# A change to a kernel

A Trainium2 kernel in raw Bass. Each change is traced through the code before it is run; then its result is given, and at the end why.

## The inputs

From the reference program:

~~~python
D_MODEL = 1024
BATCH = 1
SEQ = 512
DEPTH = 2
HEAD_DIM = 64
FOX_HEADS = 6
DIFF_HEADS = 4
DIFF_QK_DIM = 32
DIFF_V_DIM = 64
DSA_HEADS = 6
DSA_KV_DIM = 64
IDX_HEADS = 4
IDX_DIM = 64
DSA_TOPK = 256
ROPE_THETA = 500000.0
ROPE_FRACTION = 4
Q_BLOCK = 128
NORM_EPS = 1e-6
FFN_HIDDEN = -(-8 * D_MODEL // (3 * 256)) * 256
MIX_WIDTH = FOX_HEADS * HEAD_DIM + DIFF_HEADS * DIFF_V_DIM + DSA_HEADS * HEAD_DIM
SPLIT_SIZES = (
    FOX_HEADS * HEAD_DIM,
    FOX_HEADS * HEAD_DIM,
    FOX_HEADS * HEAD_DIM,
    FOX_HEADS,
    DIFF_HEADS * 2 * DIFF_QK_DIM,
    DIFF_HEADS * 2 * DIFF_QK_DIM,
    DIFF_HEADS * DIFF_V_DIM,
    DSA_HEADS * HEAD_DIM,
    DSA_KV_DIM,
    DSA_KV_DIM,
    IDX_HEADS * IDX_DIM,
    IDX_DIM,
    IDX_HEADS,
)
IN_WIDTH = sum(SPLIT_SIZES)
GRID_W = 64
CTX_LEN = 256
ROPE_THETA_2 = 10000.0
A_HEADS = 8
A_KV_HEADS = 2
A_WINDOW = 128
A_BLOCK = 128
B_HEADS = 8
B_Q_LORA = 384
B_KV_LORA = 256
B_NOPE = 64
B_ROPE = 32
B_V = 64
B_BLOCK = 128
def setup_inputs(seed=0):
    out = dict(first_inputs(seed))
    for name, value in second_inputs(seed + 1).items():
        if name != "x":
            out[name + "_2"] = value
    return out
def setup_inputs(seed=0):
    import zlib
    import numpy as np
    out = dict(_drawn_inputs(seed))
    spreads = {}
    factors = {'attn_norm': 4.018,
     'fox_qn': 8.0,
     'fox_kn': 8.0,
     'diff_qn': 8.0,
     'diff_kn': 8.0,
     'diff_lk1': 4.837,
     'diff_lq2': 2.741,
     'diff_subln': 8.0,
     'dsa_qn': 8.0,
     'dsa_kn': 8.0,
     'ffn_norm': 4.813,
     'ctx_2': 3.185,
     'ada_b_2': 8.0,
     'norm_g_2': 8.0,
     'a_sink_2': 8.0,
     'b_q_norm_g_2': 8.0,
     'b_w_uq_2': 5.306,
     'b_kv_norm_g_2': 8.0,
     'c_rpb_2': 8.0}
    for name, (base, spread) in spreads.items():
        noise = np.random.default_rng([zlib.crc32(name.encode()), seed]).standard_normal(out[name].shape)
        drawn = base * np.exp(spread * noise) if base else spread * noise
        out[name] = __import__('jax').numpy.asarray(drawn.astype(out[name].dtype))
    for name, factor in factors.items():
        out[name] = (out[name] * factor).astype(out[name].dtype)
    return out
~~~

## The kernel

This version passes the check below. Parts that the changes do not touch are left out, as marked.

~~~python
from contextlib import ExitStack
import numpy as np
import concourse.bass as bass
from concourse import mybir
F32 = mybir.dt.float32
F32R = mybir.dt.float32r
ALU = mybir.AluOpType
ACT = mybir.ActivationFunctionType
AX = mybir.AxisListType
ds = bass.ds
P = 128
DM = 1024
KD = DM // P
S = 512
# ... lines 15 to 24 left out
FH, DH, SH, IH = 6, 4, 6, 4
# ... lines 26 to 70 left out
    before, after, free = np.where(j >= i, 0, NEG), np.where(j <= i, 0, NEG), np.zeros((P, P))
# ... lines 72 to 108 left out
    def then_inc(self, *a):
        return self
class Chain:
    def __init__(self, sem):
        self.sem, self.n = sem, 1
    def step(self, ins):
        self.n = self.n + 1
        return ins.then_inc(self.sem, 1)
    def wait(self, e):
        if not (isinstance(self.n, int) and self.n == 1):
            e.wait_ge(self.sem, self.n)
# ... lines 120 to 129 left out
def build_program(nc, I, consts, out):
    ctx = ExitStack()
    with ctx:
# ... lines 133 to 150 left out
        stat = fixed("stat", [P, 24])
# ... lines 152 to 161 left out
        R = X0 + KD * S * 4
# ... lines 163 to 215 left out
        class Scratch:
            def __init__(self, tag, staged_at, rest, blocks=12, width=96):
# ... lines 218 to 222 left out
                self.probs_t = [at(f"probs_t{tag}{i}", [P, 6 * P], F32, rest + 18432 + 3072 * i) for i in range(2)]
# ... lines 224 to 229 left out
        ps = ctx.enter_context(nc.psum_tensor("ps", [P, 8, 512], F32))
# ... lines 231 to 242 left out
        def semaphore(name):
            sems[name] = ctx.enter_context(nc.semaphore(name))
            return sems[name]
        class Signals:
            pass
        sig = Signals()
        sig.consts = semaphore("consts")
        sig.pad_done = semaphore("pad_done")
        sig.pad_store = semaphore("pad_store")
        sig.out_stored = semaphore("out_stored")
        sig.w_high_done = semaphore("w_high_done")
        sig.w_low_done = semaphore("w_low_done")
        sig.w_used = semaphore("w_used")
        sig.bank_done = semaphore("bank_done")
        sig.evac_act = semaphore("evac_act")
        sig.evac_vec = semaphore("evac_vec")
        sig.sq_ready = semaphore("sq_ready")
        sig.sum_step = semaphore("sum_step")
        sig.root_ready = semaphore("root_ready")
        sig.inv_ready = semaphore("inv_ready")
        sig.full_ready = semaphore("full_ready")
        sig.part_high = semaphore("part_high")
        sig.part_low = semaphore("part_low")
        sig.ctx_part = semaphore("ctx_part")
        sig.staged_ready = semaphore("staged_ready")
        sig.qk_bank = semaphore("qk_bank")
        sig.qk_ready = semaphore("qk_ready")
        sig.qk_low = semaphore("qk_low")
        sig.scores_ready = semaphore("scores_ready")
        sig.max_ready = semaphore("max_ready")
# ... lines 273 to 278 stand in the diff
        sig.prep_vec = semaphore("prep_vec")
        sig.prep_pe = semaphore("prep_pe")
        sig.turn_bank = semaphore("turn_bank")
        sig.turn_full = semaphore("turn_full")
        sig.turn_high = semaphore("turn_high")
        sig.turn_low = semaphore("turn_low")
        sig.z_store0 = semaphore("z_store0")
        sig.z_store1 = semaphore("z_store1")
        sig.z_load0 = semaphore("z_load0")
        sig.z_load1 = semaphore("z_load1")
        sig.silu_ready = semaphore("silu_ready")
        sig.prod_ready = semaphore("prod_ready")
        sig.bias_load0 = semaphore("bias_load0")
        sig.bias_load1 = semaphore("bias_load1")
        sig.bias_masked = semaphore("bias_masked")
        sig.pool_prep = semaphore("pool_prep")
        sig.mod_ready = semaphore("mod_ready")
        sig.ada_landed = semaphore("ada_landed")
        sig.ada_added = semaphore("ada_added")
        sig.ada_done = semaphore("ada_done")
        sig.ada_taken = semaphore("ada_taken")
        sig.cond_ready = semaphore("cond_ready")
        sig.x_turned = semaphore("x_turned")
        sig.x_copied = semaphore("x_copied")
        sig.idx_turned = semaphore("idx_turned")
        sig.idx_copied = semaphore("idx_copied")
        sig.idx_scores = semaphore("idx_scores")
        sig.idx_relu = semaphore("idx_relu")
        sig.idx_used = semaphore("idx_used")
        sig.combined = semaphore("combined")
# ... lines 309 to 313 left out
        def alone(e):
            e.sem_inc(stands_alone, 1)
# ... lines 316 to 324 left out
        def cut_high(e, B, j, size):
            e.wait_ge(landed[j % 2], B["pair"] * 16 + 16 * (j // 2 + 1))
            e.wait_ge(sig.w_used, B["piece"] + j + 1)
            e.activation(w_high[j % 2][:, 0:size], w_raw[j % 2][:, 0:size], ACT.Copy).then_inc(sig.w_high_done, 1)
# ... lines 329 to 334 left out
        def three(e, dst, wh, wl, hh, hl, stationary, start, stop):
            for a, (w, h) in enumerate(((wh, hh), (wh, hl), (wl, hh))):
                lhs, rhs = (w, h) if stationary == "w" else (h, w)
                mm = e.matmul(dst, lhs, rhs, start=start and a == 0, stop=stop and a == 2)
# ... lines 339 to 345 left out
        class Product(Stage):
# ... lines 347 to 372 left out
            def chunk(self, e, start, k, m):
                if self.paced and m == 0:
                    e.wait_ge(sig.part_low, start["part_low"] - KD + k + 1)
# ... lines 376 to 398 left out
            def cuts(self, e, B, i, odd, cut, ch=None):
# ... lines 400 to 403 left out
                last = isinstance(i, int) and i == self.groups - 1
# ... lines 405 to 420 left out
            def tensor(self, e, B, L, ch):
                start = B
                def body(e, B, i, odd):
                    k0 = self.k_at
                    for j, nk in enumerate(self.kts):
# ... lines 426 to 428 left out
                        first, last = j == 0, j == self.pieces - 1
                        for n, (b, m, t0, nt) in enumerate(self.order()):
# ... lines 431 to 434 left out
                            for kk in range(nk):
# ... lines 436 to 438 left out
                                if self.mode == "tok":
                                    mm = three(e, ps[:, b, 0:self.width], wh[:, kk, :], wl[:, kk, :],
                                               self.hi[:, k, cols], self.lo[:, k, cols], "h", st, sp)
                                else:
                                    n1 = min(nt, S)
                                    mm = three(e, ps[:, b, 0:n1], wh[:, kk, cols], wl[:, kk, cols],
                                               self.hi[:, k, t0:t0 + n1], self.lo[:, k, t0:t0 + n1], "w", st, sp)
                            if last and n < self.all_banks - 1:
                                mm.then_inc(sig.bank_done, 1)
                        mm.then_inc(sig.w_used, 1)
# ... lines 449 to 451 left out
        class InProduct(Product):
# ... lines 453 to 461 left out
            def sync(self, e, B, L, ch):
                def body(e, B, i, odd):
# ... lines 464 to 468 left out
                    e.wait_ge(sig.sq_ready, B["sq_ready"])
                    e.wait_ge(sig.ada_added, B["ada_added"])
                    e.dma_start(ada_w[:, :, 0:n * P], by_k(I["ada_w_2"], 0, KD, ds(i * (self.share * P), n * P), L)).then_inc(sig.ada_landed, 16)
                self.each(e, B, ch, body)
            def between(self, e, B, i, cut, ch):
# ... lines 474 to 477 left out
                for k in range(4 * cut, 4 * cut + 4):
                    for v in range(2):
# ... lines 480 to 484 left out
                        if k == KD - 1:
                            ins.then_inc(sig.ada_added, 1)
                        else:
                            ch.step(ins)
                    if k < KD - 1:
                        ch.wait(e)
            def more_tensor(self, e, B, L, i):
                e.wait_ge(sig.ada_added, B["ada_added"] + 2)
                e.wait_ge(sig.ada_taken, B["ada_taken"])
                for m in range(self.mod_tiles(i)):
                    for v in range(2):
                        mm = e.matmul(ps[:, 5, 2 * m + v:2 * m + v + 1], ada_acc[:, v, m * P:(m + 1) * P], ones[:, 0:1],
                                      start=True, stop=True)
                mm.then_inc(sig.ada_done, 1)
            def more_vector(self, e, B, L, i):
# ... lines 500 to 503 left out
                e.tensor_tensor(mod[:].rearrange("p l k v -> p (l k) v")[:, ds(at, n), :],
                                ps[:, 5, 0:2 * n].rearrange("p (k v) -> p k v", v=2),
                                cols[:, ds(at + VEC_AT["ada_b_2"], n)].unsqueeze(2).to_broadcast([P, n, 2]), ALU.add).then_inc(sig.ada_taken, 1)
# ... lines 507 to 541 left out
        class AddOut(Evac):
# ... lines 543 to 548 left out
            def vector(self, e, B, L, st, i, ch):
                for n, (b, m, t0, nt) in enumerate(st.order()):
# ... lines 551 to 556 left out
                    else:
                        g = mod[:, self.gate, 16 + k, (0 if t0 == 0 else 1):(1 if t0 == 0 else 2)]
                        e.scalar_tensor_tensor(out=x, in0=ps[:, b, 0:nt], scalar=g, in1=x, op0=ALU.mult, op1=ALU.add).then_inc(sig.evac_vec, 1)
# ... lines 560 to 579 left out
        class GateUp(Product):
# ... lines 581 to 591 left out
            def tensor(self, e, B, L, ch):
                start = B
                def body(e, B, i, odd):
                    for j in range(2):
                        need_piece(e, B, j)
                        wh, wl = (w[j][:, :].rearrange("p (k c) -> p k c", k=KD) for w in (w_high, w_low))
                        for m in range(2):
# ... lines 599 to 602 left out
                            for k in range(KD):
                                self.chunk(e, start, k, b)
                                mm = three(e, ps[:, b, :], wh[:, k, m * P:(m + 1) * P], wl[:, k, m * P:(m + 1) * P],
                                           self.hi[:, k, :], self.lo[:, k, :], "w", k == 0, k == KD - 1)
                            if m == 0:
                                mm.then_inc(sig.bank_done, 1)
                        mm.then_inc(sig.w_used, 1)
                self.each(e, B, ch, body)
        class GatedOut(Evac):
# ... lines 612 to 620 left out
            def scalar(self, e, B, L, st, i, ch):
                for m in range(2):
                    self.need(e, B, st, m)
                    e.wait_ge(sig.part_low, B["part_low"])
                    e.activation(gated[:, m, :], ps[:, m, :], ACT.Silu).then_inc(sig.silu_ready, 1)
                for m in range(2):
                    e.wait_ge(sig.prod_ready, B["prod_ready"] + m + 1)
                    e.activation(act_hi[:, ds(i * 2 + m, 1), :], gated[:, m:m + 1, :], ACT.Copy).then_inc(sig.part_high, 1)
            def vector(self, e, B, L, st, i, ch):
                for m in range(2):
                    e.wait_ge(sig.silu_ready, B["silu_ready"] + m + 1)
                    self.need(e, B, st, 2 + m)
                    e.tensor_tensor(gated[:, m, :], ps[:, 2 + m, :], gated[:, m, :], ALU.mult).then_inc(sig.prod_ready, 1)
                for m in range(2):
                    e.wait_ge(sig.part_high, B["part_high"] + m + 1)
                    e.tensor_tensor(act_lo[:, ds(i * 2 + m, 1), :], gated[:, m:m + 1, :],
                                        act_hi[:, ds(i * 2 + m, 1), :].bitcast(F32), ALU.subtract).then_inc(sig.part_low, 1)
        class WideProduct(Product):
# ... lines 639 to 687 left out
            def tensor(self, e, B, L, ch):
                last_pair = self.pieces // 2 - 1
                def body(e, B, p, k):
                    for j in range(2):
# ... lines 692 to 695 left out
                        first, last = p == 0 and j == 0, p == last_pair and j == 1
                        for m in range(KD):
                            for kk in range(nk):
                                rows_k = ds(k + kk, 1)
                                mm = three(e, ps[:, m, :], wh[:, kk, m * P:(m + 1) * P], wl[:, kk, m * P:(m + 1) * P],
# ... lines 701 to 703 left out
                            if last and m < KD - 1:
                                mm.then_inc(sig.bank_done, 1)
                        mm.then_inc(sig.w_used, 1)
                        k = k + nk
                self.pairs(e, B, ch, body)
        class Norm(Stage):
# ... lines 710 to 714 left out
            def scalar(self, e, B, L, ch):
                ns = self.ns
                for n, k in enumerate(self.chunks):
# ... lines 718 to 721 left out
                    ins.then_inc(sig.sq_ready, 1)
                e.wait_ge(sig.sum_step, B["sum_step"] + len(self.chunks))
                for si, (src, nt, t0, gain, shift) in enumerate(self.spans):
                    ins = e.activation(ns.root[:, t0:t0 + nt], ps[:, si, 0:nt], ACT.Sqrt, scale=1.0 / self.n, bias=eps_col[:, 0:1])
                ins.then_inc(sig.root_ready, 1)
                T = sum(s[1] for s in self.spans)
                for n, k in enumerate(self.chunks):
                    e.wait_ge(sig.full_ready, B["full_ready"] + n + 1)
                    e.activation(self.hi[:, self.k_at + n, 0:T], ns.full[:, n % 2, 0:T], ACT.Copy).then_inc(sig.part_high, 1)
            def tensor(self, e, B, L, ch):
                for n in range(len(self.chunks)):
                    e.wait_ge(sig.sq_ready, B["sq_ready"] + n + 1)
                    for si, (src, nt, t0, gain, shift) in enumerate(self.spans):
                        mm = e.matmul(ps[:, si, 0:nt], ones[:], self.ns.sq[:, n % 2, t0:t0 + nt], start=n == 0,
                                      stop=n == len(self.chunks) - 1)
                    mm.then_inc(sig.sum_step, 1)
            def vector(self, e, B, L, ch):
                ns = self.ns
                T = sum(s[1] for s in self.spans)
                e.wait_ge(sig.root_ready, B["root_ready"] + 1)
                e.reciprocal(ns.inv[:, 0:T], ns.root[:, 0:T]).then_inc(sig.inv_ready, 1)
                e.wait_ge(sig.inv_ready, B["inv_ready"] + 1)
                def full(n):
                    k = self.chunks[n]
                    if n >= 2:
                        e.wait_ge(sig.part_low, B["part_low"] + n - 1)
                    for src, nt, t0, gain, shift in self.spans:
                        ins = e.scalar_tensor_tensor(out=ns.full[:, n % 2, t0:t0 + nt], in0=src[:, k, :], scalar=gain(L, k),
                                                     in1=ns.inv[:, t0:t0 + nt], op0=ALU.mult, op1=ALU.mult)
                        if shift:
                            ch.step(ins)
                    if self.spans[0][4]:
                        ch.wait(e)
# ... lines 755 to 757 left out
                    ins.then_inc(sig.full_ready, 1)
                full(0)
                for n in range(len(self.chunks)):
                    if n + 1 < len(self.chunks):
                        full(n + 1)
                    e.wait_ge(sig.part_high, B["part_high"] + n + 1)
                    e.tensor_tensor(self.lo[:, self.k_at + n, 0:T], ns.full[:, n % 2, 0:T],
                                        self.hi[:, self.k_at + n, 0:T].bitcast(F32), ALU.subtract).then_inc(sig.part_low, 1)
        def backwards(a):
            return a.rearrange("p (r c) -> p r c", c=64)[:, :, ::-1]
        class Attention(Stage):
            def __init__(self, sc, width, nq, nk, tiles, runs, stage, value, store, scale, sink_of=None, bias=False, side=None, copies=1):
                self.sc, self.width, self.nq, self.nk, self.tiles, self.runs = sc, width, nq, nk, tiles, runs
                self.stage, self.value, self.store, self.scale, self.sink_of, self.bias = stage, value, store, scale, sink_of, bias
                self.side, self.copies, self.rows = side, copies, copies * width
                self.turned = "qk_ready" if copies == 1 else "qk_low"
                self.blocks = nq + nk
                self.chunks = [(a, min(a + 4, self.blocks)) for a in range(0, self.blocks, 4)]
                self.turns = [[(a, min(a + 4, len(t[1]))) for a in range(0, len(t[1]), 4)] for t in tiles]
                self.nturn = sum(len(t) for t in self.turns)
# ... lines 778 to 784 stand in the diff
                    self.per.update({"bias_load0": 32, "bias_load1": 32, "bias_masked": 2})
                self.npairs = sum(n for _, n, _ in runs)
                self.counts = {k: v * self.npairs for k, v in self.per.items()}
            def each(self, e, B, ch, body):
                done = 0
                for h0, n, extra in self.runs:
                    b0 = B.at(self.per, done)
                    last = done + n == self.npairs
                    looped = n - 1 if last else n
                    if looped == 1:
                        body(e, b0, h0, extra, False)
                    elif looped:
                        ch.loop(e, looped, lambda e, i: body(e, b0.at(self.per, i), h0 + i * 2, extra, False))
                    if last:
                        body(e, B.at(self.per, done + n - 1), h0 + 2 * (n - 1), extra, True)
                    done += n
            def step(self, s):
                return s // len(self.tiles), s % len(self.tiles)
            def turn_count(self, s):
                heads, t = self.step(s)
                return heads * self.nturn + sum(len(self.turns[x]) for x in range(t))
            def gpsimd(self, e, B, L, ch):
                nch, T = len(self.chunks), len(self.tiles)
                def body(e, B, h, extra, last):
                    for par in range(2):
                        e.wait_ge(sig.qk_bank, B["qk_bank"] + (par - 1) * nch)
                        alone(e)
                        ins = self.stage(e, self.sc.staged[par], h + par, extra, par)
# ... lines 813 to 815 left out
                    if self.bias:
                        for par in range(2):
                            e.wait_ge(sig.max_ready, B["max_ready"] + (par - 1) * T)
# ... lines 819 to 825 left out
            def tensor(self, e, B, L, ch):
                sc, w, nch, T = self.sc, self.rows, len(self.chunks), len(self.tiles)
                def turn_qk(e, B, par, c):
# ... lines 829 to 833 left out
                    alone(e)
                    for x in range(a, b):
                        mm = e.transpose(ps[0:w, 6, (x - a) * P:(x - a + 1) * P], sc.staged[par % 2][:, x, 0:w], ident)
                    mm.then_inc(sig.qk_bank, 1)
                def scores(e, B, s):
# ... lines 839 to 842 left out
                    e.wait_ge(sig.probs_ready, B["probs_ready"] + s - 1)
                    turned = sc.qk_t[par % 2] if self.copies == 1 else sc.qk_parts[par % 2]
                    q = turned[0:w, block * P:(block + 1) * P]
                    col = 0
                    while col < len(keys):
# ... lines 848 to 850 left out
                        kt = self.nq + keys[col]
                        bank = 2 * (s % 2) + col // 4
                        dst = ps[:, bank, (col % 4) * P:(col % 4 + run) * P]
                        mm = e.matmul(dst, q, turned[0:w, kt * P:(kt + run) * P], start=True, stop=self.copies != 2)
                        if self.copies == 2:
                            k_low = sc.k_low[par % 2][0:self.width, keys[col] * P:(keys[col] + run) * P]
                            mm = e.matmul(dst, turned[0:self.width, block * P:(block + 1) * P], k_low, start=False, stop=True)
                        col += run
                    mm.then_inc(sig.scores_ready, 1)
                def turn_probs(e, B, s):
                    par, t = self.step(s)
                    e.wait_ge(sig.probs_ready, B["probs_ready"] + s + 1)
                    n = self.turn_count(s)
                    for c, (a, b) in enumerate(self.turns[t]):
                        bank = 4 + (n + c) % 2
                        e.wait_ge(sig.turned_ready, B["turned_ready"] + n + c - 1)
                        for x in range(a, b):
                            mm = e.transpose(ps[:, bank, (x - a) * P:(x - a + 1) * P],
                                             sc.probs[s % 2][:, x * P:(x + 1) * P], ident)
                        mm.then_inc(sig.probs_turned, 1)
                def values(e, B, s, h, extra):
# ... lines 872 to 880 stand in the diff
                    turn_qk(e, B, 0, c)
                scores(e, B, 0)
                def body(e, B, h, extra, last):
                    for s in range(2 * T):
                        par, t = self.step(s)
                        if not (last and s == 2 * T - 1):
                            scores(e, B, s + 1)
                        if t < nch and not (last and par):
                            turn_qk(e, B, par + 1, t)
                        turn_probs(e, B, s)
                        if s:
                            values(e, B, s - 1, h, extra)
                    values(e, B, 2 * T - 1, h, extra)
                assert nch <= len(self.tiles) - 1
                self.each(e, B, ch, body)
            def scalar(self, e, B, L, ch):
                sc, w, nch, T = self.sc, self.rows, len(self.chunks), len(self.tiles)
                def copy_qk(e, B, par, c):
# ... lines 899 to 901 left out
                    e.wait_ge(sig.scores_ready, B["scores_ready"] + (par - 1) * T)
                    src = ps[0:w, 6, 0:(b - a) * P]
                    dst = (sc.qk_t if self.copies == 1 else sc.qk_parts)[par % 2][0:w, a * P:b * P]
                    if self.bias and b <= self.nq:
                        src, dst = backwards(src), dst.rearrange("p (r c) -> p r c", c=64)
                    e.activation(dst, src, ACT.Copy).then_inc(sig.qk_ready, 1)
                def exps(e, B, s, h):
                    par, t = self.step(s)
# ... lines 910 to 916 stand in the diff
                        ch.step(e.activation(stat[:, 20 + p4:21 + p4], sink[:, self.sink_of(h + par)], ACT.Exp,
                                             bias=stat[:, p2:p2 + 1], scale=self.scale))
# ... lines 919 to 932 stand in the diff
                def cut_qk(e, B, par, c):
                    a, b = self.chunks[c]
                    parts = sc.qk_parts[par % 2]
                    e.wait_ge(sig.qk_ready, B["qk_ready"] + par * nch + c + 1)
                    cuts = []
                    if a < self.nq:
                        n = min(b, self.nq)
                        cuts.append((parts[w:2 * w, a * P:n * P], ps[w:2 * w, 6, 0:(n - a) * P], parts[w:2 * w, a * P:n * P]))
                    if b > self.nq:
# ... lines 942 to 946 left out
                        else:
                            cuts.append((sc.k_low[par % 2][0:w, (n - self.nq) * P:(b - self.nq) * P], src[0:w, :], parts[0:w, n * P:b * P]))
# ... lines 949 to 955 left out
                    ins.then_inc(sig.qk_low, 1)
# ... lines 957 to 959 left out
                def maxima(e, B, s, h):
# ... lines 961 to 963 left out
                    p2 = s % 2
                    e.wait_ge(sig.scores_ready, B["scores_ready"] + s + 1)
                    e.wait_ge(sig.probs_ready, B["probs_ready"] + s - 1)
                    src = ps[:, 2 * p2:2 * p2 + 2, :].rearrange("p b c -> p (b c)")
                    mx = stat[:, 2 + p2:3 + p2]
                    seed = -3.4e38
                    if self.sink_of:
                        alone(e)
                        ch.step(e.tensor_copy(stat[:, 12 + p2:13 + p2], sink[:, self.sink_of(h + par)]))
                        ch.wait(e)
                        seed = stat[:, 12 + p2:13 + p2]
                    if mask is None:
                        ch.step(e.reduce_max(mx, src[:, 0:n], AX.X))
                    else:
                        m, nm = mask
                        if nm < n:
                            ch.step(e.reduce_max(stat[:, 10 + p2:11 + p2], src[:, nm:n], AX.X))
                            ch.wait(e)
                            seed = stat[:, 10 + p2:11 + p2]
# ... lines 983 to 985 left out
                        alone(e)
                        ch.step(e.tensor_tensor_reduce(a, a, m(par % 2), 1.0, seed, ALU.add, ALU.max, mx))
                    ch.wait(e)
                    e.tensor_scalar(stat[:, p2:p2 + 1], mx, -self.scale, None, ALU.mult).then_inc(sig.max_ready, 1)
                def copy_turned(e, B, s):
                    par, t = self.step(s)
                    n = self.turn_count(s)
                    for c, (a, b) in enumerate(self.turns[t]):
                        e.wait_ge(sig.probs_turned, B["probs_turned"] + n + c + 1)
# ... lines 995 to 1012 stand in the diff
                        if not (last and s == 2 * T - 1):
                            maxima(e, B, s + 1, h)
# ... lines 1015 to 1025 stand in the diff
                self.reverse = reverse
                self.o_tok, self.nt, self.hi, self.lo, self.gate = o_tok, nt, hi, lo, gate
                self.T = nt * P
                self.counts = {"turn_bank": KD, "turn_full": KD if gate else 0, "turn_high": KD, "turn_low": KD}
                if gate:
                    self.counts.update({"z_load0": 16 * KD // 2, "z_load1": 16 * KD // 2})
            def src(self, k):
                return ps[:, 2 * (k % 4):2 * (k % 4) + 2, :].rearrange("p b c -> p (b c)")[:, 0:self.T]
            def tensor(self, e, B, L, ch):
                for k in range(KD):
                    if k >= 4:
                        e.wait_ge(sig.turn_low, B["turn_low"] + k - 3)
                    for t in range(self.nt):
                        mm = e.transpose(ps[:, 2 * (k % 4) + t // 4, (t % 4) * P:(t % 4 + 1) * P],
                                         self.o_tok[:, t, k * P:(k + 1) * P], ident)
                    mm.then_inc(sig.turn_bank, 1)
            def scalar(self, e, B, L, ch):
                def load(k):
                    if k >= 2:
                        e.wait_ge(sig.turn_full, B["turn_full"] + k - 1)
                    e.dma_start(z_in[:, k % 2, 0:self.T], z_dram[:, k, 0:self.T]).then_inc(sems[f"z_load{k % 2}"], 16)
# ... lines 1047 to 1049 left out
                for k in range(KD):
                    if self.gate:
                        e.wait_ge(sig.turn_full, B["turn_full"] + k + 1)
                        e.activation(self.hi[:, k, :], o_gated[:, k % 2, 0:self.T], ACT.Copy).then_inc(sig.turn_high, 1)
                        if k + 2 < KD:
                            load(k + 2)
                    else:
                        e.wait_ge(sig.turn_bank, B["turn_bank"] + k + 1)
                        e.activation(self.hi[:, k, :], self.src(k), ACT.Copy).then_inc(sig.turn_high, 1)
            def vector(self, e, B, L, ch):
                def full(k):
# ... lines 1061 to 1064 left out
                    o, s, z = o_gated[:, k % 2, 0:self.T], self.src(k), z_in[:, k % 2, 0:self.T]
# ... lines 1066 to 1068 left out
                    e.tensor_tensor(o, s, z, ALU.mult).then_inc(sig.turn_full, 1)
                if self.gate:
                    full(0)
                for k in range(KD):
                    if self.gate and k + 1 < KD:
                        full(k + 1)
                    e.wait_ge(sig.turn_high, B["turn_high"] + k + 1)
                    full_src = o_gated[:, k % 2, 0:self.T] if self.gate else self.src(k)
# ... lines 1077 to 1084 left out
        class Start(Stage):
# ... lines 1086 to 1106 left out
            def tensor(self, e, B, L, ch):
                e.wait_ge(sig.consts, B["consts"] + 16 * LOADS)
                e.transpose(ps[:, 0, 0:125], vecs[:], ident[0:125, 0:125]).then_inc(sig.x_turned, 1)
                for k in range(KD):
# ... lines 1111 to 1113 left out
                    for t in range(NT):
                        mm = e.transpose(ps[:, bank, t * P:(t + 1) * P], x_rows[:, t, k * P:(k + 1) * P], ident)
                    mm.then_inc(sig.x_turned, 1)
            def vector(self, e, B, L, ch):
                e.sem_inc(sig.evac_vec, 8)
                e.sem_inc(sig.prod_ready, 2)
                e.memset(eps_col[:], EPS).then_inc(sig.prep_vec, 1)
# ... lines 1121 to 1141 left out
        def rotate(e, ch, x1, x2, c, s, tmps):
            a, b, c2, d = tmps
            ch.wait(e)
# ... lines 1145 to 1148 left out
            ch.wait(e)
# ... lines 1150 to 1155 left out
        class Heads(Stage):
            counts = {"prep_act": 6, "prep_vec": 6, "prep_pe": 1}
            def scalar(self, e, B, L, ch):
                for t in range(NT):
# ... lines 1160 to 1163 left out
                    ins.then_inc(sig.prep_act, 1)
                e.wait_ge(sig.prep_vec, B["prep_vec"] + 1)
                ch.step(e.activation(lam[:, 2:4], lam[:, 0:2], ACT.Exp))
                ch.step(e.activation(small[:, 468:492], small[:, 444:468], ACT.Exp, scale=-1.0))
                ch.wait(e)
                e.activation(small[:, 492:516], small[:, 468:492], ACT.Ln, bias=ones[:, 0:1]).then_inc(sig.prep_act, 1)
                e.wait_ge(sig.prep_vec, B["prep_vec"] + 2)
# ... lines 1171 to 1175 left out
                ins.then_inc(sig.prep_act, 1)
            def vector(self, e, B, L, ch):
                ch.step(e.tensor_copy(rows_l[:].unsqueeze(1), rows[:, ds(L, 1), :]))
                ch.wait(e)
# ... lines 1180 to 1186 left out
                ch.wait(e)
                ch.step(e.tensor_tensor_reduce(small[:, 588:620], row("diff_lq2"), row("diff_lk2"), 1.0, 0.0, ALU.mult, ALU.add, lam[:, 1:2]))
                ch.step(e.tensor_scalar(mn, zf, 0.0, None, ALU.min))
                e.scalar_tensor_tensor(out=az, in0=zf, scalar=-1.0, in1=zf, op0=ALU.mult, op1=ALU.max).then_inc(sig.prep_vec, 1)
                e.wait_ge(sig.prep_act, B["prep_act"] + NT)
# ... lines 1192 to 1197 left out
                ins.then_inc(sig.prep_vec, 1)
                e.wait_ge(sig.prep_act, B["prep_act"] + NT + 1)
                ch.wait(e)
                e.tensor_tensor(lf, mn, lg, ALU.subtract).then_inc(sig.prep_vec, 1)
                ch.step(e.tensor_tensor(lam[:, 4:5], lam[:, 3:4], lam[:, 2:3], ALU.subtract))
                ch.wait(e)
# ... lines 1204 to 1208 left out
                e.wait_ge(sig.prep_act, B["prep_act"] + NT + 2)
                ch.step(e.reciprocal(small[:, 280:420], small[:, 140:280]))
                ch.wait(e)
# ... lines 1212 to 1214 left out
                ch.wait(e)
# ... lines 1216 to 1227 left out
                e.tensor_copy(gate_cols[:, 0, :, :, 0], cum).then_inc(sig.prep_vec, 1)
                ch.step(e.tensor_scalar(gate_cols[:, 1, :, :, 1], cum, -1.0, None, ALU.mult))
                e.memset(gate_cols[:, 0, :, :, 1], 1.0).then_inc(sig.prep_vec, 1)
                e.memset(gate_cols[:, 1, :, :, 0], 1.0).then_inc(sig.prep_vec, 1)
            def tensor(self, e, B, L, ch):
                e.wait_ge(sig.prep_vec, B["prep_vec"] + 3)
                tri = cst("tri")
                for t in range(NT):
                    for j in range(t + 1):
                        mm = e.matmul(ps[:, 0, t * FH:(t + 1) * FH], tri if j == t else ones[:],
                                      small[:, 540 + j * FH:540 + (j + 1) * FH], start=j == 0, stop=j == t)
                mm.then_inc(sig.prep_pe, 1)
        class Index(Stage):
            counts = {"idx_turned": 5, "idx_copied": 5, "idx_scores": 12, "idx_relu": 12, "idx_used": 12}
            order = [(t, h) for t in range(1, NT) for h in range(IH)]
            def tensor(self, e, B, L, ch):
                for c in range(5):
                    tiles, col = (range(1, NT), IQ + 64 * c) if c < 4 else (range(NT), IK)
                    for n, t in enumerate(tiles):
                        mm = e.transpose(ps[0:64, c, n * P:(n + 1) * P], proj[:, t, col:col + 64], ident)
                    mm.then_inc(sig.idx_turned, 1)
# ... lines 1249 to 1255 left out
            def scalar(self, e, B, L, ch):
                for c in range(5):
                    w = 384 if c < 4 else 512
                    e.wait_ge(sig.idx_turned, B["idx_turned"] + c + 1)
                    e.activation(idx_t[:, c * 384:c * 384 + w], ps[0:64, c, 0:w], ACT.Copy).then_inc(sig.idx_copied, 1)
# ... lines 1261 to 1265 left out
            def vector(self, e, B, L, ch):
                causal = cst("causal")
                ch.step(e.tensor_copy(keep_mask[:, 0, 0:P], causal[:, 384:512]))
                for n, (t, h) in enumerate(self.order):
# ... lines 1270 to 1274 left out
                    sc = score_tile(t)
# ... lines 1276 to 1326 left out
        class ContextIn(Stage):
# ... lines 1328 to 1330 left out
            def tensor(self, e, B, L, ch):
                e.wait_ge(sig.ctx_part, B["ctx_part"] + 16)
                for k in range(KD):
                    for t in range(NC):
                        mm = e.transpose(ps[:, k, t * P:(t + 1) * P], x_rows[:, t, k * P:(k + 1) * P], ident)
# ... lines 1336 to 1340 left out
        class ModGain(Stage):
            counts = {"mod_ready": 1}
            def vector(self, e, B, L, ch):
# ... lines 1344 to 1346 left out
                e.scalar_tensor_tensor(out=m, in0=m, scalar=1.0, in1=bc(g, [P, DEPTH, KD, 2]), op0=ALU.add, op1=ALU.mult).then_inc(sig.mod_ready, 1)
# ... lines 1348 to 1360 left out
        class Finish(Norm):
# ... lines 1362 to 1366 left out
            def scalar(self, e, B, L, ch):
                for k in range(KD):
                    if k >= 2:
                        e.wait_ge(sig.sum_step, B["sum_step"] + k - 1)
                    e.activation(self.ns.sq[:, k % 2, 0:S], x_t[:, k, :], ACT.Square).then_inc(sig.sq_ready, 1)
                e.wait_ge(sig.sum_step, B["sum_step"] + KD)
                e.activation(self.ns.root[:, 0:S], ps[:, 0, :], ACT.Sqrt, scale=1.0 / DM, bias=eps_col[:, 0:1]).then_inc(sig.root_ready, 1)
            def vector(self, e, B, L, ch):
                ns = self.ns
                e.wait_ge(sig.root_ready, B["root_ready"] + 1)
                e.reciprocal(ns.inv[:, 0:S], ns.root[:, 0:S]).then_inc(sig.inv_ready, 1)
                e.wait_ge(sig.inv_ready, B["inv_ready"] + 1)
                for k in range(KD):
                    e.scalar_tensor_tensor(out=x_t[:, k, :], in0=x_t[:, k, :], scalar=self.spans[0][3](0, k),
                                               in1=ns.inv[:, 0:S], op0=ALU.mult, op1=ALU.mult).then_inc(sig.full_ready, 1)
# ... lines 1382 to 1384 left out
            def tensor(self, e, B, L, ch):
                Norm.tensor(self, e, B, L, ch)
                e.wait_ge(sig.full_ready, B["full_ready"] + KD)
                for t in range(NT):
                    for k in range(KD):
                        mm = e.transpose(ps[:, 2 * t + k // 4, (k % 4) * P:(k % 4 + 1) * P], x_t[:, k, t * P:(t + 1) * P], ident)
                    mm.then_inc(sig.x_turned, 1)
# ... lines 1392 to 1539 left out
        def enter(e, B, before, but=()):
            for n in sorted({n for s in before for n, v in s.counts.items() if v and n not in STREAM + but}):
                e.wait_ge(sems[n], B[n])
        def run(e, engine, ch, barrier=True):
# ... lines 1544 to 1548 left out
            def play(e, B, L, stages, before):
                for s in stages:
                    f, used = METHODS[engine](s)
                    if used:
                        if barrier and before:
                            paced = engine == "tensor" and s.paced
                            enter(e, B, before, ("part_high", "part_low", "full_ready") if paced else ())
                            ch.wait(e)
                            alone(e)
# ... lines 1558 to 1566 left out
            def f(s):
                m = pick(s)
                return m, m.__func__ is not Stage.sync
            return f
        METHODS = {"sync": method("sync", lambda s: s.sync), "scalar": method("scalar", lambda s: s.scalar),
                   "vector": method("vector", lambda s: s.vector), "tensor": method("tensor", lambda s: s.tensor),
                   "gpsimd": method("gpsimd", lambda s: s.gpsimd)}
        PIPELINED = ("qk_bank", "scores_ready", "max_ready", "probs_ready", "probs_turned", "turned_ready", "o_ready", "o_done")
# ... lines 1575 to 1583 stand in the diff
            "gpsimd": ["staged_ready", "bias_masked", "pool_prep"],
        }
        assert sorted(sum(SIGNALS.values(), [])) == sorted(n for n in names if not n.startswith(("w_", "bias_load")))
        block = ctx.enter_context(nc.Block())
        @block.sync
        def _(sp):
            run(sp, "sync", Chain(sp_chain), barrier=False)
        @block.scalar
# ... lines 1592 to 1594 left out
        def _(dve):
            dve.memset(stat[:], 0.0).then_inc(sig.w_low_done, 2)
# ... lines 1597 to 1623 left out
~~~

## The check

Each version is built for the chip and then run in the instruction-level simulator with its race detector on. The run must end, and the outputs must be finite and agree with the reference within bounds. A version can fail by a data race, a semaphore race, a deadlock, NaN or inf, wrong values, a read of memory that it has not written, or a refusal by the build. The simulator fills memory that was never written with NaN and refuses most reads of bytes that still belong to an earlier tile.

## Change 1, to the kernel above

~~~diff
--- before.py
+++ after.py
@@ -273,6 +273,7 @@
         sig.probs_ready = semaphore("probs_ready")
         sig.probs_turned = semaphore("probs_turned")
         sig.turned_ready = semaphore("turned_ready")
+        sig.sum_inverse = semaphore("sum_inverse")
         sig.o_ready = semaphore("o_ready")
         sig.o_done = semaphore("o_done")
         sig.prep_act = semaphore("prep_act")
@@ -778,7 +779,8 @@
                 T = len(tiles)
                 self.per = {"staged_ready": 2, "qk_bank": 2 * len(self.chunks), "qk_ready": 2 * len(self.chunks),
                             "scores_ready": 2 * T, "max_ready": 2 * T, "probs_ready": 2 * T,
-                            "probs_turned": 2 * self.nturn, "turned_ready": 2 * self.nturn, "o_ready": 2 * T, "o_done": 2 * T}
+                            "probs_turned": 2 * self.nturn, "turned_ready": 2 * self.nturn, "o_ready": 2 * T, "o_done": 2 * T,
+                            "sum_inverse": 2 * T}
                 if copies > 1:
                     self.per["qk_low"] = self.per["qk_ready"]
                 if bias:
@@ -872,9 +874,9 @@
                     par, t = self.step(s)
                     keys = self.tiles[t][1]
                     e.wait_ge(sig.turned_ready, B["turned_ready"] + self.turn_count(s + 1))
-                    e.wait_ge(sig.o_done, B["o_done"] + s)
+                    e.wait_ge(sig.o_done, B["o_done"] + s - 1)
                     for x, kt in enumerate(keys):
-                        mm = e.matmul(ps[:, 7, 0:64], sc.probs_t[s % 2][:, x * P:(x + 1) * P], self.value(h, par, kt, extra),
+                        mm = e.matmul(ps[:, 7, 64 * (s % 2):64 * (s % 2) + 64], sc.probs_t[s % 2][:, x * P:(x + 1) * P], self.value(h, par, kt, extra),
                                       start=x == 0, stop=x == len(keys) - 1)
                     mm.then_inc(sig.o_ready, 1)
                 for c in range(nch):
@@ -910,7 +912,6 @@
                     n = len(self.tiles[t][1]) * P
                     e.wait_ge(sig.max_ready, B["max_ready"] + s + 1)
                     e.wait_ge(sig.probs_turned, B["probs_turned"] + self.turn_count(s - 1))
-                    e.wait_ge(sig.o_done, B["o_done"] + s - 3)
                     p2, p4 = s % 2, s % 4
                     if self.sink_of:
                         alone(e)
@@ -919,14 +920,27 @@
                     src = ps[:, 2 * p2:2 * p2 + 2, :].rearrange("p b c -> p (b c)")[:, 0:n]
                     e.activation(sc.probs[p2][:, 0:n], src, ACT.Exp, bias=stat[:, p2:p2 + 1], scale=self.scale,
                                      accum_out=stat[:, 16 + p4:17 + p4]).then_inc(sig.probs_ready, 1)
+                def normalise(e, B, s, h, extra):
+                    par, t = self.step(s)
+                    p4 = s % 4
+                    e.wait_ge(sig.sum_inverse, B["sum_inverse"] + s + 1)
+                    e.wait_ge(sig.o_ready, B["o_ready"] + s + 1)
+                    alone(e)
+                    e.activation(self.store(h, par, t, extra), ps[:, 7, 64 * (s % 2):64 * (s % 2) + 64], ACT.Copy,
+                                 scale=stat[:, 4 + p4:5 + p4]).then_inc(sig.o_done, 1)
                 for c in range(nch):
                     copy_qk(e, B, 0, c)
+                exps(e, B, 0, self.runs[0][0])
                 def body(e, B, h, extra, last):
                     for s in range(2 * T):
                         par, t = self.step(s)
-                        exps(e, B, s, h)
                         if t < nch and not (last and par):
                             copy_qk(e, B, par + 1, t)
+                        if not (last and s == 2 * T - 1):
+                            exps(e, B, s + 1, h)
+                        if s:
+                            normalise(e, B, s - 1, h, extra)
+                    normalise(e, B, 2 * T - 1, h, extra)
                 self.each(e, B, ch, body)
             def vector(self, e, B, L, ch):
                 sc, T, w, nch = self.sc, len(self.tiles), self.width, len(self.chunks)
@@ -995,18 +1009,14 @@
                         if c == 0:
                             e.wait_ge(sig.o_ready, B["o_ready"] + s - 1)
                         e.tensor_copy(sc.probs_t[s % 2][:, a * P:b * P], ps[:, 4 + (n + c) % 2, 0:(b - a) * P]).then_inc(sig.turned_ready, 1)
-                def normalise(e, B, s, h, extra):
-                    par, t = self.step(s)
-                    p2, p4 = s % 2, s % 4
+                def invert(e, B, s):
+                    p4 = s % 4
                     total = stat[:, 16 + p4:17 + p4]
-                    e.wait_ge(sig.o_ready, B["o_ready"] + s + 1)
+                    e.wait_ge(sig.o_done, B["o_done"] + s - 3)
                     if self.sink_of:
                         ch.step(e.tensor_tensor(total, total, stat[:, 20 + p4:21 + p4], ALU.add))
                         ch.wait(e)
-                    ch.step(e.reciprocal(stat[:, 6 + p2:7 + p2], total))
-                    ch.wait(e)
-                    alone(e)
-                    e.tensor_scalar(self.store(h, par, t, extra), ps[:, 7, 0:64], stat[:, 6 + p2:7 + p2], None, ALU.mult).then_inc(sig.o_done, 1)
+                    e.reciprocal(stat[:, 4 + p4:5 + p4], total).then_inc(sig.sum_inverse, 1)
                 maxima(e, B, 0, self.runs[0][0])
                 def body(e, B, h, extra, last):
                     for s in range(2 * T):
@@ -1015,11 +1025,9 @@
                         copy_turned(e, B, s)
                         if self.copies > 1 and s % T < nch and not (last and s >= T):
                             cut_qk(e, B, s // T + 1, s % T)
-                        if s:
-                            normalise(e, B, s - 1, h, extra)
+                        invert(e, B, s)
                         if self.side:
                             self.side(e, ch, last, s)
-                    normalise(e, B, 2 * T - 1, h, extra)
                 self.each(e, B, ch, body)
         class TurnOut(Stage):
             def __init__(self, o_tok, nt, hi, lo, gate, reverse=False):
@@ -1575,9 +1583,9 @@
         HEAD_START = 16
         SIGNALS = {
             "sync": ["ada_landed", "consts", "pad_done", "pad_store", "out_stored"],
-            "scalar": ["sq_ready", "root_ready", "part_high", "qk_ready", "probs_ready", "prep_act", "turn_high", "z_store0",
+            "scalar": ["o_done", "sq_ready", "root_ready", "part_high", "qk_ready", "probs_ready", "prep_act", "turn_high", "z_store0",
                        "z_store1", "z_load0", "z_load1", "silu_ready", "cond_ready", "idx_copied", "idx_relu", "evac_act", "ctx_part"],
-            "vector": ["qk_low", "ada_added", "ada_taken", "inv_ready", "full_ready", "part_low", "max_ready", "turned_ready", "o_done", "prep_vec", "turn_full",
+            "vector": ["qk_low", "ada_added", "ada_taken", "inv_ready", "full_ready", "part_low", "max_ready", "turned_ready", "sum_inverse", "prep_vec", "turn_full",
                        "turn_low", "prod_ready", "x_copied", "mod_ready", "idx_used", "combined", "evac_vec"],
             "tensor": ["ada_done", "bank_done", "sum_step", "qk_bank", "scores_ready", "probs_turned", "o_ready", "prep_pe", "turn_bank",
                        "x_turned", "idx_turned", "idx_scores"],
~~~

### Trace

1. The diff, hunk by hunk.
 - A semaphore `sum_inverse` is added, counted `2 * T` per pair in `per`.
 - `values` waits `o_done + s - 1` instead of `+ s`, and writes bank 7 at columns `64 * (s % 2)` onward instead of 0:64.
 - `exps` loses `o_done + s - 3`.
 - ScalarE gains `normalise`: it reads bank 7 and `stat` column 4+p4, writes `self.store(...)`, and increments `o_done`. `exps` moves one step ahead, with `exps(0)` before the body.
 - VectorE's `normalise` becomes `invert`: it writes `stat` column 4+p4 and increments `sum_inverse`.
 - `SIGNALS` moves `o_done` to scalar and adds `sum_inverse` to vector.

2. Names and registration. Does the `SIGNALS` assert still hold? `sum_inverse` is created once and listed once; `o_done` leaves "vector" and enters "scalar". `PIPELINED` does not list `sum_inverse`, but its waits, `B["sum_inverse"] + s + 1` in `normalise` and the base itself in `enter`, are never below the base, so no head start is needed for it. The lines that use `PIPELINED` are left out.

3. `stat` column 16+p4, the row sum. The wait removed from `exps(s)` protected it from `normalise(s-4)`. Now `invert(s-4)` reads it. On ScalarE, `exps(s)` is issued in body step s-1, after `normalise(s-3)` of step s-2, which waited `sum_inverse + s - 2`. That means inverts 0 to s-3 have completed, so s-4 is covered. For s = 5, `normalise(2)` needs three inverts and invert 1 is among them. Closed by `e.wait_ge(sig.sum_inverse, B["sum_inverse"] + s + 1)`.

4. Does `invert(s)` read a sum already written? It has no `probs_ready` wait of its own. `copy_turned(s)` precedes it on VectorE and waits `probs_turned` for all turns of s. TensorE's `turn_probs(s)` first waits `probs_ready + s + 1`, which `exps(s)` raises on completion. The sum, and the sink exponential issued before it, reach VectorE by this chain. The in-place sink addition is followed by `ch.wait(e)` before the reciprocal.

5. `stat` column 4+p4. The columns are 4 to 7, where the old ones were 6 and 7; the printed neighbours use 0 to 3, 10 to 13 and 16 to 23. The overwrite by `invert(s)` waits `o_done + s - 3`, so `normalise(s-4)` has read it. The read waits `sum_inverse`. Whether `side` touches columns 4 and 5 is in unseen lines.

6. Body boundaries. `exps(2T)` of one body is step 0 of the next, and uses p4 = 2T % 4. For four query tiles 2T is 8, so p4 is 0 and agrees with `invert(0)`. The tile lists are left out; SEQ 512 over 128 rows gives four where no context tiles are added. `maxima(s + 1, h)` already addresses the next pair as h + par with par = 2, and `exps` now matches it. The last body skips `exps(2T)` and the prelude supplies one, so the count stays 2T per pair.

7. Deadlock, first trips. ScalarE: `exps(0)`, `copy_qk(1,0)`, `exps(1)`; then `copy_qk(1,1)` if present, `exps(2)`, `normalise(0)`. TensorE: `scores(0)`, `scores(1)`, `turn_qk`, `turn_probs(0)`, `scores(2)`, `turn_qk`, `turn_probs(1)`, `values(0)`. `scores(2)` needs `probs_ready` 1, `turn_probs(1)` needs 2, and both come before `normalise(0)`. `normalise(0)` needs `values(0)` and `invert(0)`. VectorE's `copy_turned(1)` needs `o_ready` 0 and `copy_turned(2)` needs 1. At the end `normalise(2T-1)` needs only `values(2T-1)`, which needs `o_done` 2T-2, already issued. No cycle appears in the printed waits.

8. Operands. ScalarE may read PSUM and takes a per-partition scale, so a `[P,1]` fp32 `stat` slice as `scale` fits. The output is `store`, whose definition is left out; later stages enter by waiting the `o_done` count.

9. Accumulation bits in bank 7. `start=x == 0` clears the bits of the whole 2 KiB bank. Does this harm the other half? `values(s-1)` finished its matmuls before `values(s)` starts on TensorE, and clearing changes bits, not data. The finished sum in the other half stays readable. No wrong value comes from this.

10. Bank 7 itself, used by two engines. Take s = 1. `values(1)` runs in TensorE body step 2, after `turn_probs(2)`. Its waits are `turned_ready` through step 1, `o_done + 0`, and earlier `probs_ready + 3`. ScalarE's `normalise(0)` is issued in its body step 1 after `exps(2)`, so `probs_ready` 3 comes before `normalise(0)` and says nothing about its end. `o_done + 0` is met with no normalise done. So `values(1)` writes bank 7, columns 64 to 127, while `normalise(0)` may still read bank 7, columns 0 to 63.

11. Does another engine supply the missing edge? `turned_ready` through step 1 needs `copy_turned(1)`, whose waits are `probs_turned` and `o_ready + 0`; `turn_probs(2)` waits `turned_ready` only. `invert(1)` waits `o_done` -2 relative to the base. None needs `normalise(0)`. Middle trip s = 5: `values(5)` needs `o_done` 4, meaning normalises 0 to 3; `normalise(4)` is free to run beside it. Across bodies `values(0)` waits the base minus 1, leaving the previous pair's `normalise(2T-1)` free likewise. Formerly `o_done + s` forced every reader out of the bank.

12. Are separate columns enough? The Trainium skill's page on PSUM states that a TensorE write and a ScalarE read in one bank and 32-partition quadrant at once collide even at disjoint columns: an error is raised, and reads may come back wrong. The matmul output and the read both cover all 128 partitions, hence every quadrant. Columns 0 to 127 of fp32 are 512 bytes, inside one 2 KiB bank. The change splits columns but not banks.

13. Remaining places. `probs_t[s % 2]` reuse is still held by `o_ready + s - 1`. Scores banks 0 to 3 are still released by `probs_ready`, and bank 6 by its old waits. Nothing else fails.

14. Weighing. The stat columns, counts and order of waits close. The one open fault is bank 7, where nothing orders `values(s)` against `normalise(s-1)`, and the pipeline makes the two ready at about the same time. The likely first failure is a PSUM bank conflict in the first Attention stage; a pass remains possible if the detector compares only bytes.

Verdict before the run: it fails with a data race (chance of passing: 27 in 100).

### Result

The version failed with a data race.

~~~text
PsumBankConflict: PSUM bank conflict (core 0): PE WRITE(ps) and the earlier Activation READ(ps) both use PSUM bank 7, partitions 0-31, and nothing orders them: the earlier instruction is Activation instruction #87 and engine PE is only synchronized with Activation instructions through #86.
Prior Instruction I-1069 : ACT Activation out=[dt.float32@o_tok1_72_set:R[Activation_tmp_1067][[4096, 128], [1, 64]]] in=[dt.float32@ps_set+3584:[[4096, 128], [1, 64]], 0, dt.float32@stat_57_set+4:[[24, 128], [1, 1]], 0] func=ActivationFunctionType.Copy  update:S[o_done]++1
Current Instruction I-9507 :  PE Matmult wait:S[o_done]>=R[PE_tmp_9437] out=[dt.float32@ps_set+3648:[[4096, 128], [1, 64]]] in=[dt.float32@proj_70_set:R[PE_tmp_9493][[11048, 128], [1, 64]], dt.float32@probs_t11_127_set:[[768, 128], [1, 128]]] start_tensor_calc=True stop_tensor_calc=False tile_size=(128, 128) tile_position=(0, 0) 
~~~

## Trying a fix

Steps 10 to 12 found it. The Matmult waiting on `o_done` is `values`, writing half `+3648`; Activation #87 is `normalise`, reading half `+3584`. PE knows Activation only through #86. Banks 0 to 6 are taken, so the weakened `o_done` wait must again count `normalise(s-1)`.

~~~diff
--- before.py
+++ after.py
@@ -875,5 +875,5 @@
                     keys = self.tiles[t][1]
                     e.wait_ge(sig.turned_ready, B["turned_ready"] + self.turn_count(s + 1))
-                    e.wait_ge(sig.o_done, B["o_done"] + s - 1)
+                    e.wait_ge(sig.o_done, B["o_done"] + s)
                     for x, kt in enumerate(keys):
                         mm = e.matmul(ps[:, 7, 64 * (s % 2):64 * (s % 2) + 64], sc.probs_t[s % 2][:, x * P:(x + 1) * P], self.value(h, par, kt, extra),
~~~

`values(s)` now starts only after `normalise(s-1)` has read bank 7, across pairs too. No cycle appears: ScalarE issues that `normalise` in body step s, needing only `values(s-1)`, `invert(s-1)` and the `exps(s+1)` before it, while `values(s)` stands in TensorE step s+1. ScalarE's normalisation, `invert` and the early `exps` remain. The risks are left-out lines: `side` on `stat` columns 4 and 5, or `store` targets. A pass is likely. Chance of passing: 83 in 100.

The patched version passed the check.

The pass confirms the restored `o_done` wait; the version was not run on a chip. It cures the fault without excess order, giving up the overlap of `values(s)` with `normalise(s-1)`, so the kept column split no longer permits one. In the forecast, "needing only" is false: `copy_qk(par + 1, t)` also precedes that `normalise` while `t < nch`. The run flagged neither `side` nor `store`, which rest on left-out lines.

## Why change 1 failed

The deciding rule is on the Trainium skill's page on PSUM: accesses by two engines to one bank and quadrant collide even at disjoint columns. Before the change, `values(s)` waited `B["o_done"] + s`, so every earlier reader had left the bank. A chip is exposed too: by that page an overlap raises `PSUM_COLLISION` and a colliding read mostly returns wrong data. How often the two would overlap was not run.

The trace in hindsight. The verdict was right. Step 10 decided it, by counting `o_done + 0` for `values(1)` against `normalise(0)`; step 12 added that separate columns are not separate banks. Step 11 is false in two places. `turn_probs(2)` does not wait `turned_ready` only: it also waits `probs_ready + 3`, as step 10 has it. The previous pair's `normalise(2T-1)` is not free beside the next `values(0)`: `turn_probs(1)`, ahead of it on TensorE, waits `probs_ready + 2`, which is raised by an `exps(1)` that ScalarE issues after that normalise. Step 14's "nothing orders `values(s)` against `normalise(s-1)`" is too wide for the same reason: where s = 0 follows a previous pair, that chain orders them. Step 7's "needs only `values(2T-1)`" leaves out the wait of `normalise(2T-1)` on `sum_inverse`, raised by `invert(2T-1)`. None of this touches the pair inside one body that failed. Recounted, `values(5)` needs four normalises, 0 to 3, and `normalise(4)` has p4 = 0, so the half and the `stat` column in the message do not by themselves tell s = 5 from s = 1.

The result settles step 14's doubt over a detector that "compares only bytes": it flagged disjoint columns. That the failure came "in the first Attention stage" is not shown by the message. Steps 2, 5, 6 and 8 lean partly on left-out lines: the uses of `PIPELINED`, `side`, the tile lists and `store`. The patched version keeps the moved `exps`, `invert`, the ScalarE `normalise` and the two column halves.

To carry over. When a change double-buffers a PSUM accumulator by columns and loosens the wait on its reader, check whether both halves lie in one bank and quadrant; if they do, the write must still be ordered after the latest read by another engine, by its own wait or by a chain of others.
